# A change to a kernel

A Trainium2 kernel in Tile. Each change is traced through the code before it is run; then its result is given, and at the end why.

## The inputs

From the reference program:

~~~python
D_MODEL = 1024
BATCH = 1
SEQ = 2048
DEPTH = 1
D_PLE = 256
GRID_W = 64
D_NA = D_MODEL // 2
NA_HEADS = 8
NA_HEAD_DIM = D_NA // NA_HEADS
NA_WIN_H = 8
NA_WIN_W = 16
NA_QBLOCK_W = 16
NA_KBLOCK_W = 32
NA_BIAS_H = 2 * NA_WIN_H - 1
NA_BIAS_W = 2 * NA_WIN_W - 1
D_ML = D_MODEL - D_NA
ML_HEADS = 4
ML_HEAD_DIM = D_ML // ML_HEADS
ML_CONV = 5
ML_CHUNK = 128
N_GATES = 4 * ML_HEADS
D_IN = 3 * D_NA + 4 * D_ML + N_GATES
D_MIX = D_NA + D_ML
N_GROUPS = 4
EXPERTS_PER_GROUP = 8
N_EXPERTS = N_GROUPS * EXPERTS_PER_GROUP
TOP_K = 2
D_EXPERT = 512
MOE_BLOCK = 128
EPS = 1e-6
NEG_INF = -1e30
kernel_name = 'hybrid_na2d_mlstm_hmoe_encoder'
_drawn_inputs = setup_inputs
def setup_inputs(seed: int = 0) -> dict:
    key = jax.random.key(seed)
    ks = jax.random.split(key, 26)
    f32 = jnp.float32
    def nrm(k, shape, scale):
        return jax.random.normal(k, shape, f32) * scale
    def gain(k, shape):
        return 1.0 + nrm(k, shape, 0.02)
    f_bias = jnp.linspace(3.0, 6.0, ML_HEADS, dtype=f32)
    b_gate = jnp.concatenate([
        nrm(ks[2], (DEPTH, ML_HEADS), 0.1),
        f_bias + nrm(ks[3], (DEPTH, ML_HEADS), 0.1),
        nrm(ks[4], (DEPTH, ML_HEADS), 0.1),
        f_bias + nrm(ks[5], (DEPTH, ML_HEADS), 0.1)], axis=-1)
    return {
        'x': nrm(ks[0], (BATCH, SEQ, D_MODEL), 1.0),
        'p': nrm(ks[1], (DEPTH, BATCH, SEQ, D_PLE), 1.0),
        'w_in': nrm(ks[6], (DEPTH, D_MODEL, D_IN), D_MODEL ** -0.5),
        'b_gate': b_gate,
        'conv_w': nrm(ks[7], (DEPTH, ML_CONV, 2 * D_ML), ML_CONV ** -0.5),
        'conv_b': nrm(ks[8], (DEPTH, 2 * D_ML), 0.02),
        'rpb': nrm(ks[9], (DEPTH, NA_HEADS, NA_BIAS_H, NA_BIAS_W), 0.1),
        'g_na': gain(ks[10], (DEPTH, D_NA)),
        'g_ml': gain(ks[11], (DEPTH, D_ML)),
        'w_out': nrm(ks[12], (DEPTH, D_MIX, D_MODEL), D_MIX ** -0.5),
        'g_mix': gain(ks[13], (DEPTH, D_MODEL)),
        'g_moe': gain(ks[14], (DEPTH, D_MODEL)),
        'w_route_group': nrm(ks[15], (DEPTH, D_MODEL, N_GROUPS), D_MODEL ** -0.5),
        'b_route_group': nrm(ks[16], (DEPTH, N_GROUPS), 0.01),
        'w_route_expert': nrm(ks[17], (DEPTH, D_MODEL, N_EXPERTS), D_MODEL ** -0.5),
        'b_route_expert': nrm(ks[18], (DEPTH, N_EXPERTS), 0.01),
        'w_exp_gate': nrm(ks[19], (DEPTH, N_EXPERTS, D_MODEL, D_EXPERT), D_MODEL ** -0.5),
        'w_exp_up': nrm(ks[20], (DEPTH, N_EXPERTS, D_MODEL, D_EXPERT), D_MODEL ** -0.5),
        'w_exp_down': nrm(ks[21], (DEPTH, N_EXPERTS, D_EXPERT, D_MODEL), D_EXPERT ** -0.5),
        'g_ple': gain(ks[22], (DEPTH, D_MODEL)),
        'w_ple': nrm(ks[23], (DEPTH, D_PLE, D_MODEL), D_PLE ** -0.5),
        'w_ple_gate': nrm(ks[24], (DEPTH, D_MODEL, D_MODEL), D_MODEL ** -0.5),
        'g_final': gain(ks[25], (D_MODEL,)),
    }
def setup_inputs(seed=0):
    import zlib
    import numpy as np
    out = dict(_drawn_inputs(seed))
    spreads = {}
    factors = {'conv_b': 5.146,
     'g_na': 8.677,
     'g_ml': 16.028,
     'b_route_group': 29.642,
     'b_route_expert': 15.853,
     'g_ple': 64.0,
     'g_final': 7.855,
     'g_moe': 4.965}
    for name, (base, spread) in spreads.items():
        noise = np.random.default_rng([zlib.crc32(name.encode()), seed]).standard_normal(out[name].shape)
        drawn = base * np.exp(spread * noise) if base else spread * noise
        out[name] = jnp.asarray(drawn.astype(out[name].dtype))
    for name, factor in factors.items():
        out[name] = (out[name] * factor).astype(out[name].dtype)
    return out
~~~

## The kernel

This version passes the check below. Parts that the changes do not touch are left out, as marked.

~~~python
import math
from contextlib import ExitStack
import concourse.bass as bass
import concourse.tile as tile
from concourse import mybir
from concourse._compat import with_exitstack
F32 = mybir.dt.float32
R32 = mybir.dt.float32r
BF16 = mybir.dt.bfloat16
I32 = mybir.dt.int32
AF = mybir.ActivationFunctionType
OP = mybir.AluOpType
# ... lines 13 to 15 left out
S = 2048
D = 1024
# ... lines 18 to 20 left out
def bcast_rows(ap, n, parts=128, off=0):
    return bass.AP(tensor=ap.tensor, offset=ap.offset + off, ap=[[0, parts], [1, n]])
# ... lines 23 to 29 left out
):
# ... lines 31 to 34 left out
    dpool = ctx.enter_context(tc.tile_pool(name="scratch", bufs=1, space=DRAM))
    cpool = ctx.enter_context(tc.tile_pool(name="consts", bufs=1))
# ... lines 37 to 41 left out
    vm_s = dpool.tile([S, 512], F32, name="vm_s")
# ... lines 43 to 56 left out
    def tok(c):
        return slice(c * 128, c * 128 + 128)
    def rsqrt(pool, ss, n, w):
# ... lines 60 to 67 left out
        for _ in range(3):
# ... lines 69 to 80 left out
    def split(hi, lo, src, sc=1.0):
        nc.scalar.activation(hi, src, AF.Copy, scale=sc)
        if isinstance(sc, float) and sc == 1.0:
            nc.vector.tensor_tensor(lo, src, hi.bitcast(F32), op=OP.subtract)
        else:
            nc.vector.scalar_tensor_tensor(lo, src, sc, hi.bitcast(F32), op0=OP.mult, op1=OP.subtract)
    def sb(stack, name, bufs, side=None):
        return stack.enter_context(tc.tile_pool(name=name, bufs=bufs, side=side, reuse_waits="tile"))
    def psb(stack, name, bufs, side=None):
        return stack.enter_context(tc.tile_pool(name=name, bufs=bufs, space=PSUM, side=side, reuse_waits="tile"))
# ... lines 91 to 95 left out
    kn_s = dpool.tile([S, 512], F32, name="kn_s")
    cb_s = dpool.tile([16, 128, 516], F32, name="cb_s")
# ... lines 98 to 100 left out
    KC0 = (0, 8, 24, 32)
    CT = (0, 1, 1, 2)
    RB = ((0, 0, 12, 0), (8, 4, 16, -4), (16, 12, 16, -4), (24, 20, 12, -4))
    u_c = cpool.tile([128, 8, 16], F32, name="u_c")
# ... lines 105 to 111 stand in the diff
        j2 = gp.tile([128, 128], I32, name="j2", tag="g_b")
        nc.gpsimd.iota(j2, pattern=[[1, 128]], base=-127, channel_multiplier=1)
        nc.vector.tensor_scalar(rev, j2, 0.0, None, op0=OP.is_equal)
        nc.vector.memset(ones, 1.0)
        def T(nm, tag=None):
            return gp.tile([128, 128], F32, name=nm, tag=tag or nm)
        def P(shape):
            return gps.tile(shape, F32, name="gps", tag="mm")
# ... lines 120 to 127 left out
        yield
# ... lines 129 to 132 left out
        nc.scalar.activation(e, e, AF.Exp, scale=-1.0)
# ... lines 134 to 152 left out
        yield
        yield
        yield
# ... lines 156 to 182 left out
        nc.scalar.activation(gd, gd, AF.Exp, scale=-1.0)
        dg = T("g_dg", "lf")
        nc.vector.tensor_scalar(dg, ident, wi[:, 127:128], None, op0=OP.mult)
        yield
        yield
        ps = P([128, 128])
        nc.tensor.matmul(ps, ones, dg, start=True, stop=True)
        nc.vector.tensor_copy(dcb.rearrange("p g c -> p (g c)"), ps)
# ... lines 191 to 196 left out
        for src, dst in ((u, u_c), (ws, ws_c), (gd, gd_c)):
            t = turned(src)
            yield
# ... lines 200 to 204 left out
        for src, dst in ((nm, nm_s), (wi, wi_s)):
            t = turned(src)
            yield
# ... lines 208 to 211 left out
    def na_phase(wk, psc):
        v_r = v_s.rearrange("(r c) d -> r c d", c=64)
        qhs, kls = [], []
        for i in range(2):
# ... lines 216 to 223 stand in the diff
        def prep(u):
            pr, hg, h, j = units[u]
            K0 = 12 * pr
            if h % 8 == 0 and j == 0:
                for i in range(2):
                    nc.gpsimd.dma_start(kls[i][64:128, :], na_bad[pr])
            if h % 4 == 0 and j == 0:
                vL = []
                for rg in range(5):
# ... lines 233 to 246 stand in the diff
                ksl = slice(K0 * 64, K0 * 64 + 1280)
                kh = kh_s[h, :, ksl]
                nc.gpsimd.dma_start(kd, bass.AP(tensor=kh.tensor, offset=kh.offset,
                                                ap=[[0, 2], [S, 64], [1, 1280]]))
                nc.gpsimd.dma_start(kl[0:64, :], kl_s[h, :, ksl])
                bt = wk.tile([128, 528], F32, name="bt")
                nc.sync.dma_start(bt, bass.AP(tensor=rp_s.tensor, offset=rp_s.offset + h * 128 * RW + 255,
                                              ap=[[RW, 128], [1, 528]]))
                cur["k"] = kd, kl, bt
            r0 = RB[pr * 2 + j][0]
            qt = wk.tile([128, 512], R32, name="qt")
# ... lines 258 to 260 left out
            mn = wk.tile([128, 4], F32, name="mn", bufs=3)
            sm = wk.tile([128, 4], F32, name="sm", bufs=3)
            return cur["k"] + (cur["v"], cur["o"][j], qt, qh, mn, sm)
        def score(u, cb, t):
            pr, hg, h, j = units[u]
            kd, kl, bt, vL, o_all, qt, qh, mn, sm = t
# ... lines 267 to 276 left out
            pt = wk.tile([128, 512], F32, name="pt", tag="pt", bufs=3)
# ... lines 278 to 280 left out
            nc.scalar.activation(pt[:, :n], pt[:, :n], AF.Exp, bias=mn[:, cb:cb + 1], scale=-1.0,
                                 accum_out=sm[:, cb:cb + 1])
            return pt
        def turn_p(u, cb, pt):
            pr, hg, h, j = units[u]
# ... lines 286 to 289 left out
            pT = wk.tile([128, 4, 128], F32, name="pT")
# ... lines 291 to 295 left out
        def weigh_v(u, cb, pT, t, po):
            pr, hg, h, j = units[u]
            kd, kl, bt, vL, o_all, qt, qh, mn, sm = t
# ... lines 299 to 302 left out
            for c in range(nch):
                nc.tensor.matmul(po[:, cb, :], pT[:, c, :], vL[rl // 4 + c][cb][:, hc:hc + 64],
                                 start=(c == 0), stop=(c == nch - 1))
            if cb == 3:
                rs = wk.tile([128, 4, 1], F32, name="rs")
                nc.vector.reciprocal(rs[:, :, 0], sm)
                nc.vector.tensor_tensor(o_all[:, :, hc:hc + 64], po, rs.to_broadcast([128, 4, 64]), op=OP.mult)
                if h % 4 == 3:
                    finish(o_all, r0, hg)
        def steps():
# ... lines 313 to 315 left out
            for i in range(n + 2):
# ... lines 317 to 321 left out
                yield
                if 1 <= i <= n:
                    u, cb = divmod(i - 1, 4)
                    Q[i - 1] = turn_p(u, cb, P.pop(i - 1))
                if 2 <= i:
# ... lines 327 to 329 left out
                    weigh_v(u, cb, Q.pop(i - 2), T[u], O[u])
                    if cb == 3:
                        del T[u], O[u]
        def finish(o_all, r0, hg):
            ss = wk.tile([128, 4, 4], F32, name="ss_o")
            for cp in range(2):
                sq = wk.tile([128, 8, 64], F32, name="sq_o", tag="pt", bufs=3)
                nc.scalar.activation(sq.rearrange("p a b -> p (a b)"),
                                     o_all[:, cp * 2:cp * 2 + 2, :].rearrange("p a b -> p (a b)"), AF.Square)
                nc.vector.tensor_reduce(ss[:, cp * 2:cp * 2 + 2, :].rearrange("p a b -> p (a b)"), sq,
                                        axis=AX.X, op=OP.add)
            r = rsqrt(wk, ss.rearrange("p a b -> p (a b)"), 64, 16)
# ... lines 342 to 353 stand in the diff
            pass
    def pull(g, n=1):
        for _ in range(n):
            if next(g, self_) is self_:
                return False
        return True
    self_ = object()
    wo = ExitStack()
    na = ExitStack()
    with ExitStack() as ph:
        apool = sb(ph, "a_act", 2)
        epool = sb(ph, "a_ev", 2)
        pmm = psb(ph, "a_mm", 3)
        gml = epool.tile([128, 512], F32, name="gml", bufs=1)
        cw = epool.tile([128, CONV, 8], F32, name="cw", bufs=1)
        cb_ = epool.tile([128, 8], F32, name="cb_", bufs=1)
        tail = epool.tile([128, 8, 4], F32, name="tail", bufs=1)
        wpools = []
        def load_w(c0, w, sc=1.0):
            wpool = wpools[-1]
            pieces = []
            for k0 in range(0, 8, 2):
                raw = wpool.tile([128, 2, w], F32, name="w_raw", tag="w_raw", bufs=3)
                nc.sync.dma_start(raw, w_in[k0 * 128:(k0 + 2) * 128, c0:c0 + w].rearrange("(k p) c -> p k c", p=128))
                hi = wpool.tile([128, 2, w], R32, name="w_hi", tag="w_hi")
                lo = wpool.tile([128, 2, w], R32, name="w_lo", tag="w_lo")
                split(hi, lo, raw, sc)
                pieces.append((hi, lo))
            return pieces
        aT = {}
        def norm_tile(xpool, ptp, b, t):
            if t == 0:
                aT[b] = tuple(apool.tile([128, 8, 512], R32, name=n_, tag=n_) for n_ in ("a_hi", "a_lo"))
            hi, lo = aT[b]
            r0 = b * 512 + t * 128
            xt = xpool.tile([128, D], F32, name="xt", bufs=3)
            nc.sync.dma_start(xt, x[r0:r0 + 128, :])
            xn = xpool.tile([128, D], F32, name="xn")
            if r0 == 0:
                nc.sync.dma_start(gm, bcast_rows(g_mix, D))
            r = rms_scale(xpool, xt, D, xn)
            nc.vector.scalar_tensor_tensor(xn, xt, r, gm, op0=OP.mult, op1=OP.mult)
            for k0 in (0, 4):
                tp = ptp.tile([128, 4, 128], F32, name="tp")
                for k in range(4):
                    nc.tensor.transpose(tp[:, k, :], xn[:, (k0 + k) * 128:(k0 + k + 1) * 128], ident)
                split(hi[:, k0:k0 + 4, t * 128:(t + 1) * 128], lo[:, k0:k0 + 4, t * 128:(t + 1) * 128], tp)
        def norm_block(xpool, ptp, b):
            for t in range(4):
                norm_tile(xpool, ptp, b, t)
        def group(ps, pairs):
            n = len(pairs)
            cols, c = 0, ps.shape[1]
            for i, (l_, r_) in enumerate(pairs):
                nc.tensor.matmul(ps, l_, r_, start=(i == 0), stop=(i == n - 1))
                cols += c
                if cols >= FILL and i < n - 1:
                    cols = 0
                    yield
        def col_group(W, ct, b):
            hi, lo = aT[b]
            ps = pmm.tile([128, 512], F32, name="mm")
            sl = slice(ct * 128, ct * 128 + 128)
            pairs = []
            for k in range(8):
                wh, wl = (w_[:, k % 2, sl] for w_ in W[k // 2])
                pairs += [(wh, hi[:, k, :]), (wh, lo[:, k, :]), (wl, hi[:, k, :])]
            yield from group(ps, pairs)
            return ps
        def row_group(W, w, b, t):
            hi, lo = aT[b]
            ps = pmm.tile([128, 512], F32, name="mm")
            sl = slice(t * 128, t * 128 + 128)
            pairs = []
            for k in range(8):
                wh, wl = (w_[:, k % 2, :w] for w_ in W[k // 2])
                pairs += [(hi[:, k, sl], wh), (hi[:, k, sl], wl), (lo[:, k, sl], wh)]
            yield from group(ps[:, :w], pairs)
            return ps
        def do_qk(W, u, b, pool, is_k):
            for ct in range(2):
                h0 = u * 4 + ct * 2
                ps = yield from col_group(W, ct, b)
                eh = pool.tile([128, 512], R32, name="eh")
                el = pool.tile([128, 512], R32, name="el")
                if is_k:
                    split(eh, el, ps)
                else:
                    perm = "p (c i j) -> p i c j"
                    split(eh.rearrange(perm, c=4, i=8), el.rearrange(perm, c=4, i=8),
# ... lines 444 to 450 left out
                yield
        def do_v(W, u, b, ts=range(4)):
            for t in ts:
                ps = yield from row_group(W, 256, b, t)
                ev = epool.tile([128, 512], F32, name="ev")
                nc.scalar.activation(ev[:, :256], ps[:, :256], AF.Copy)
# ... lines 457 to 465 stand in the diff
                nv = max(0, min(512 - c0, 260))
                no = max(0, min(1024 - c0, 260)) - nv
                if nv:
                    nc.scalar.activation(ev[:, :nv], ps[:, :nv], AF.Copy)
                    nc.scalar.dma_start(vm_s[tok(tt), c0:c0 + nv], ev[:, :nv])
                if no:
                    oc = c0 + nv - 512
                    eo = ev[:, nv:nv + no]
                    nc.scalar.activation(eo, ps[:, nv:nv + no], AF.Tanh, scale=0.5)
                    nc.vector.scalar_tensor_tensor(eo, eo, 1.0, gml[:, oc:oc + no], op0=OP.add, op1=OP.mult)
                    nc.gpsimd.dma_start(so_s[tok(tt), oc:oc + no], eo)
                if u == 3:
                    gp = ps[:, 244:260].rearrange("p (d i h) -> p d i h", d=2, i=2)
                    bv = bg.rearrange("p (d i h) -> p d i h", d=2, i=2)
                    for d, cc in ((0, tt), (1, 15 - tt)):
                        nc.vector.tensor_tensor(g_i[:, d, :, cc], gp[:, d, 0, :], bv[:, d, 0, :], op=OP.add)
                        nc.vector.tensor_tensor(g_f[:, d, :, cc], gp[:, d, 1, :], bv[:, d, 1, :], op=OP.add)
                yield
        held = []
        def natural_k(left=0):
            while len(held) > left:
                h, t0, n, acc = held.pop(0)
                for j0 in (0, 512):
                    m = min(n - j0, 512)
                    if m <= 0:
                        continue
                    full, rest = divmod(m, 128)
                    tp = pmm.tile([128, 4, 128], F32, name="mm")
                    kt = epool.tile([128, 4, 128], F32, name="ev")
                    for j in range(0, m, 128):
                        w = min(128, m - j)
                        nc.tensor.transpose(tp[0:w, j // 128, :], acc[:, j0 + j:j0 + j + w], ident)
                    hs = slice(h * 128, h * 128 + 128)
                    r0 = t0 + j0
                    if full:
                        nc.scalar.activation(kt[:, :full, :], tp[:, :full, :], AF.Copy)
                        nc.scalar.dma_start(kn_s[r0:r0 + full * 128, hs].rearrange("(j p) e -> p j e", p=128),
                                            kt[:, :full, :])
                    if rest:
                        nc.scalar.activation(kt[0:rest, full, :], tp[0:rest, full, :], AF.Copy)
                        nc.scalar.dma_start(kn_s[r0 + full * 128:r0 + m, hs], kt[0:rest, full, :])
        def do_mqk(W, u, b):
            for ct in range(2):
                c = u * 2 + ct
                z = epool.tile([128, 520], F32, name="z")
                o0 = 2 if b == 0 else 4
                if b == 0:
                    nc.vector.memset(z[:, 0:2], 0.0)
                else:
                    nc.vector.tensor_copy(z[:, 0:4], tail[:, c, :])
# ... lines 516 to 528 stand in the diff
                                                   op0=OP.mult, op1=OP.add)
                nc.scalar.activation(z[:, :n], acc[:, :n], AF.Tanh)
                if c < 4:
                    nc.vector.tensor_scalar(z[:, :n], z[:, :n], 1.0, 128.0 ** -0.5, op0=OP.add, op1=OP.mult)
                    nc.vector.tensor_tensor(acc[:, :n], acc[:, :n], z[:, :n], op=OP.mult)
                else:
                    nc.vector.scalar_tensor_tensor(acc[:, :n], z[:, :n], 1.0, acc[:, :n], op0=OP.add, op1=OP.mult)
                nc.gpsimd.dma_start(qk_s[c * 128:c * 128 + 128, t0:t0 + n], acc[:, :n])
                if c >= 4:
# ... lines 538 to 544 stand in the diff
            def unit(kind, u):
                if kind == "q":
                    return load_w(u * 256, 256, 0.125), lambda W, b: do_qk(W, u, b, xpool, False)
                if kind == "k":
                    return load_w(512 + u * 256, 256), lambda W, b: do_qk(W, u, b, xpool, True)
                if kind == "v":
                    return load_w(1024 + u * 256, 256), lambda W, b: do_v(W, u, b)
                if kind == "g":
                    return load_w(2560 + u * 260, 260), lambda W, b: do_vog(W, u, b)
                return load_w(1536 + u * 256, 256), lambda W, b: do_mqk(W, u, b)
            def run(units, blocks):
                us = [unit(*u) for u in units]
                for b in blocks:
                    for W, f in us:
                        drain(f(W, b))
            def late(units, blocks):
                us = [unit(*units[0])]
                for i in range(len(units)):
                    if i + 1 < len(units):
                        us.append(unit(*units[i + 1]))
                    W, f = us[i]
# ... lines 566 to 572 stand in the diff
                for u in range(2):
                    drain(do_v(Wv[u], u, 0, (t,)))
            Wq = unit("q", 0)
            norm_block(xpool, ptp, 1)
            drain(Wq[1](Wq[0], 0))
# ... lines 578 to 583 stand in the diff
            nc.sync.dma_start(cb_, conv_b[0].rearrange("(c p) -> p c", p=128))
            for t_ in (gml, cw, cb_):
                nc.vector.tensor_scalar(t_, t_, 0.5, None, op0=OP.mult)
            rt = xpool.tile([8, 26, 32], F32, name="xt", bufs=3)
            nc.vector.memset(rt, 0.0)
            nc.sync.dma_start(rt[:, 5:20, 0:31], rpb[0])
            for i in range(8):
                nc.sync.dma_start(bass.AP(tensor=rp_s.tensor, offset=rp_s.offset + i * (16 * RW + 32),
                                          ap=[[128 * RW, 8], [RW + 1, 16], [1, 832]]),
# ... lines 593 to 619 stand in the diff
    w2 = cpool.tile([128, 16], F32, name="w2")
    lcs = ExitStack()
    lc = sb(lcs, "l_c", 1)
    with ExitStack() as ph:
        lw = sb(ph, "l_w", 2)
        pqk = psb(ph, "l_qk", 1)
        pst = psb(ph, "l_st", 2)
        io = lc.tile([128, 128], F32, name="io")
# ... lines 628 to 633 stand in the diff
            nc.vector.tensor_scalar(m[:, 0, :], ji, 0.0, NEG, op0=op, op1=OP.mult)
            mk.append(m.to_broadcast([128, 4, 128]))
        gmo = lc.tile([128, D], F32, name="gmo")
        nc.sync.dma_start(gmo, bcast_rows(g_moe, D))
# ... lines 638 to 681 stand in the diff
            kT = lw.tile([128, 4, 128], F32, name="kT")
            nc.sync.dma_start(kT, qv[:, 4:8, tok(c)])
            qk = pqk.tile([128, 4, 128], F32, name="qk")
            for h in range(4):
                nc.tensor.matmul(qk[:, h, :], kT[:, h, :], qT[:, h, :], start=True, stop=True)
            out_ = []
            for d in range(2):
                cc = c if d == 0 else 15 - c
                bc = lw.tile([128, 4, 128], F32, name="bc")
                nc.sync.dma_start(bc, bass.AP(tensor=nm_s.tensor, offset=nm_s.offset + (d * 64 + cc) * 128,
                                              ap=[[0, 128], [2048, 4], [1, 128]]))
                qw = lw.tile([128, 4, 128], F32, name="qw", bufs=4)
                nc.sync.dma_start(qw, bass.AP(tensor=wi_s.tensor, offset=wi_s.offset + (d * 64 + cc) * 128,
                                              ap=[[0, 128], [2048, 4], [1, 128]]))
                nc.gpsimd.tensor_tensor(bc, bc, mk[d], op=OP.add)
                nc.gpsimd.tensor_tensor(qw, qw, qT, op=OP.mult)
                E = lw.tile([128, 4, 128], F32, name="E", bufs=4)
                for h in range(4):
                    nc.scalar.activation(E[:, h, :], bc[:, h, :], AF.Exp, bias=u_c[:, d * 4 + h, cc:cc + 1])
                nc.vector.tensor_tensor(E, qk, E, op=OP.mult)
# ... lines 702 to 736 stand in the diff
        for k in range(8):
            raw = lw.tile([128, D], F32, name="wo_raw", tag="tT", bufs=1)
# ... lines 739 to 745 stand in the diff
        pmm = psb(ph, "l_mm", 3)
        def mix(c, d, hf, Eq, v1, Cd):
            cc = c if d == 0 else 15 - c
            E, qw = Eq
            dn = lw.tile([128, 4], F32, name="dn")
            for hp_ in range(2):
                nd = pnd.tile([128, 2, 129], F32, name="nd", tag="nd")
                for j in range(2):
                    h = hp_ * 2 + j
                    nc.tensor.matmul(nd[:, j, :], E[:, h, :], v1[:, h, :], start=True, stop=False)
                    nc.tensor.matmul(nd[:, j, :], qw[:, h, :], Cd[:, h, :], start=False, stop=True)
                dv = dn[:, hp_ * 2:hp_ * 2 + 2]
                gv = gd_c[:, d * 4 + hp_ * 2:d * 4 + hp_ * 2 + 2, cc]
# ... lines 759 to 761 left out
                for j in range(2):
                    h = hp_ * 2 + j
                    src = nd[:, j, 0:128]
                    if d == 0:
                        nc.scalar.activation(hf[:, h, :], src, AF.Copy, scale=dn[:, h:h + 1])
# ... lines 767 to 769 left out
        def head_norm(hf, so):
            ss = lw.tile([128, 4], F32, name="ss_m")
            sq = lw.tile([128, 128], F32, name="sq_m", bufs=1)
            for h in range(4):
                nc.scalar.activation(sq, hf[:, h, :], AF.Square, accum_out=ss[:, h:h + 1])
            r = rsqrt(lw, ss, 128, 4)
# ... lines 776 to 778 left out
        def turn(c, hf):
            yn = lw.tile([128, 512], F32, name="yn")
            nc.sync.dma_start(yn, yn_s[tok(c), :])
            yh = lw.tile([128, 8, 128], R32, name="yh")
            yl = lw.tile([128, 8, 128], R32, name="yl")
            for k0 in (0, 4):
                ty = pmm.tile([128, 4, 128], F32, name="mm")
# ... lines 786 to 788 left out
                split(yh[:, k0:k0 + 4, :], yl[:, k0:k0 + 4, :], ty)
            return yh, yl
        def project(c2, yh, yl, hx):
            ps = pmm.tile([128, 512], F32, name="mm")
# ... lines 793 to 809 left out
                tp = pmm.tile([128, 4, 128], F32, name="mm")
# ... lines 811 to 815 left out
            lg = pmm.tile([128, 36], F32, name="mm")
# ... lines 817 to 826 left out
        og = lc.tile([128, 16, 4], F32, name="og")
        sm = [lc.tile([128, 16], F32, name=f"sm{j}") for j in range(6)]
        def tt(o, a, b_, op):
            nc.vector.tensor_tensor(o, a, b_, op=op)
        def be(ap, n=32, c=16):
            return ap.rearrange("p (o e) -> p o e", o=1).to_broadcast([128, c, n])
        def top_two(ca, cb):
            nb = cb - ca
            cc = slice(ca, cb)
            def b3(ap, n):
                return ap[:, cc].rearrange("p (c o) -> p c o", o=1).to_broadcast([128, nb, n])
            def red(o, src, op):
                nc.vector.tensor_reduce(o[:, cc], src[:, cc], axis=AX.X, op=op)
            def first_max(m, ix, eq, src, n):
                e_ = eq[:, cc]
                red(m, src, OP.max)
                tt(e_, src[:, cc], b3(m, n), OP.is_lt)
# ... lines 844 to 847 left out
            g_, e_, f_ = gl[:, cc], el[:, cc], el2[:, cc]
            tt(g_, logit[:, cc, 0:4], be(br[:, 0:4], 4, nb), OP.add)
            tt(e_, logit[:, cc, 4:36], be(br[:, 4:36], 32, nb), OP.add)
            first_max(gm_, ix, og, gl, 4)
            tt(g_, g_, b3(gm_, 4), OP.subtract)
            nc.scalar.activation(g_, g_, AF.Exp)
            red(gs, gl, OP.add)
            nc.vector.tensor_scalar(og[:, cc], og[:, cc], 1.0, 1e30, op0=OP.subtract, op1=OP.mult)
            tt(e_.rearrange("p c (g k) -> p c g k", g=4), e_.rearrange("p c (g k) -> p c g k", g=4),
               og[:, cc].rearrange("p c (g o) -> p c g o", o=1).to_broadcast([128, nb, 4, 8]), OP.add)
            first_max(m1, ix, oh1, el, 32)
            nc.vector.scalar_tensor_tensor(f_, oh1[:, cc], NEG, e_, op0=OP.mult, op1=OP.add)
            first_max(m2, ix, oh2, el2, 32)
            tt(oh[:, cc], oh1[:, cc], oh2[:, cc], OP.add)
# ... lines 862 to 864 left out
            m1, m2, gs, zs = m1[:, cc], m2[:, cc], gs[:, cc], zs[:, cc]
# ... lines 866 to 868 left out
            tt(m2, m2, zs, OP.mult)
            tt(m1, m2, zs, OP.add)
            nc.vector.reciprocal(m1, m1)
            nc.vector.reciprocal(gs, gs)
# ... lines 873 to 879 stand in the diff
                if 0 <= c1 < 16:
                    Eqs, (v1, Cb, kn, so) = s0.pop(c1)
# ... lines 882 to 892 stand in the diff
                    s1[c1] = hf
                if 0 <= c2 < 16:
                    s2[c2] = turn(c2, s1.pop(c2))
                if 0 <= c3 < 16:
                    yh, yl = s2.pop(c3)
                    hx = lw.tile([128, D], F32, name="hx")
                    nc.sync.dma_start(hx, x[tok(c3), :])
                    project(0, yh, yl, hx)
                if 0 <= c4 < 16:
                    hx4, r4 = s3.pop(c4)
                    tT = turn_t(hx4)
                if i < 16:
                    s0[i] = scores(i), sides(i)
                if 0 <= c3 < 16:
                    project(1, yh, yl, hx)
                    s3[c3] = norm_t(c3, hx)
# ... lines 909 to 912 left out
    wo.close()
    if stop <= 3:
        return
    idx = cpool.tile([128, NT], I32, name="idx")
    dst = cpool.tile([128, NT], I32, name="dst")
    eid = cpool.tile([1, 32], I32, name="eid")
    oid = cpool.tile([1, NOV], I32, name="oid")
    novr = cpool.tile([1, 1], I32, name="novr")
    with ExitStack() as ph:
        pp = sb(ph, "p_w", 2, "right")
        pps = psb(ph, "p_ps", 2)
        rp = sb(ph, "r_w", 1, "right")
        rps = psb(ph, "r_ps", 1)
# ... lines 926 to 1047 left out
            tp = pps.tile([128, 2, 128], F32, name="ptp")
# ... lines 1049 to 1055 left out
                ps = pps.tile([128, 512], F32, name="pmm")
# ... lines 1057 to 1067 left out
    with ExitStack() as ph:
        NPC = 14
        wp = ph.enter_context(tc.tile_pool(name="m_w", reuse_waits="tile", bufs=NPC))
        pgu = ph.enter_context(tc.tile_pool(name="m_gu", reuse_waits="tile", bufs=4, space=PSUM))
        ptr = ph.enter_context(tc.tile_pool(name="m_tr", reuse_waits="tile", bufs=2, space=PSUM))
        py = ph.enter_context(tc.tile_pool(name="m_y", reuse_waits="tile", bufs=2, space=PSUM))
# ... lines 1074 to 1078 left out
        def piece(src, sc=1.0):
            raw = wp.tile([128, D], F32, name="m_raw", tag="m_raw", bufs=4)
            nc.sync.dma_start(raw.rearrange("p (k c) -> p k c", k=src.shape[1]), src)
            hi = wp.tile([128, D], R32, name="m_hi", tag="m_hi")
            lo = wp.tile([128, D], R32, name="m_lo", tag="m_lo")
# ... lines 1084 to 1089 left out
        def turn_in(pool, src, n, nm, bufs, out_):
            hi = pool.tile([128, n, 128], R32, name=nm + "h", bufs=bufs)
            lo = pool.tile([128, n, 128], R32, name=nm + "l", bufs=bufs)
# ... lines 1093 to 1099 left out
        def transposed(pool, src, n, nm, bufs):
            out_ = []
            drain(turn_in(pool, src, n, nm, bufs, out_))
# ... lines 1103 to 1114 left out
        with tc.tile_pool(name="m_x", reuse_waits="tile", bufs=2) as mp:
# ... lines 1116 to 1141 left out
            def down(h_, weights, ds_, side=None, again=False):
# ... lines 1143 to 1147 left out
                    ps_y = py.tile([128, 512], F32, name="py")
                    prod([(ps_y, hh, hl)], weights, 1024, c2 * 512)
                    nc.scalar.activation(yo[:, c2 * 512:c2 * 512 + 512], ps_y, AF.Copy)
                st = nc.gpsimd.indirect_dma_start(
# ... lines 1152 to 1171 left out
            with tc.For_i(0, nov) as j:
# ... lines 1173 to 1180 left out
                drain(turn_x(gather([ox]), xs))
# ... lines 1182 to 1184 left out
                us = banks(xs)
# ... lines 1186 to 1196 left out
            with tc.manual_schedule(engines={mybir.EngineType.PE}):
                xs = []
                drain(turn_x(xg0, xs))
                last = None
                for n, r in enumerate(order + [None]):
# ... lines 1202 to 1240 left out
                    else:
                        wup = pieces(w_exp_up, ev)
                        us = banks(xs)
# ... lines 1244 to 1246 left out
                        drain(tx)
# ... lines 1248 to 1252 left out
        ep = ph.enter_context(tc.tile_pool(name="e_x", reuse_waits="tile", bufs=2))
# ... lines 1254 to 1324 left out
def kernel(**inputs):
# ... lines 1326 to 1329 left out
    for name, a in host_arrays(inputs).items():
        arrays[f"in_{name}_dram"] = a
        args.append(nc.dram_tensor(f"in_{name}_dram", a.shape, mybir.dt.from_np(a.dtype), kind="ExternalInput").ap())
    args.append(nc.dram_tensor("out_0_dram", (1, S, D), F32, kind="ExternalOutput").ap())
# ... lines 1334 to 1337 left out
~~~

## The check

Each version is built for the chip and then run in the instruction-level simulator with its race detector on. The run must end, and the outputs must be finite and agree with the reference within bounds. A version can fail by a data race, a semaphore race, a deadlock, NaN or inf, wrong values, a read of memory that it has not written, or a refusal by the build. The simulator fills memory that was never written with NaN and refuses most reads of bytes that still belong to an earlier tile. Tile gives a tile its slot at its first write; tiles of one tag take their slots in the order in which the code first writes them, while other ready work may be reordered; a deadlock over slots is found when the kernel is built. The race detector takes semaphore waits and drains, with what follows from them, as order. Queue order serves between TensorE's matmuls and transposes, except in the row-tile case below; on another engine it does not order a compute instruction's write after an earlier compute instruction's read, whatever the distance. It also counts as data races, when nothing orders them, two engines on one PSUM bank and 32-partition quadrant, reads included; two matmuls from different row tiles of one tiling mode into one bank and quadrant; and two Pool instructions in which different Q7 cores both read or both write the same 16 partitions, the cores being counted from each operand's start partition. A wait on an engine's compute instruction covers its earlier compute instructions. Most reads of SBUF or PSUM bytes last written under another tensor's name are refused, padding included.

## Change 1, to the kernel above

~~~diff
--- before.py
+++ after.py
@@ -105,7 +105,6 @@
     ws_c = cpool.tile([128, 8, 16], F32, name="ws_c")
     gd_c = cpool.tile([128, 8, 16], F32, name="gd_c")
     dcb = cpool.tile([128, 8, 16], F32, name="dcb")
-    logit = cpool.tile([128, 16, 36], F32, name="logit")
     rev = cpool.tile([128, 128], F32, name="rev")
     ones = cpool.tile([128, 128], F32, name="ones")
     def gate_prep(gp, gps):
@@ -216,8 +215,6 @@
             qhs.append(wk.tile([128, 512], R32, name=f"qh{i}", bufs=1))
             kls.append(wk.tile([128, 1280], R32, name=f"kl{i}", bufs=1))
             nc.gpsimd.dma_start(qhs[i][64:128, :], na_hot[i])
-        gna = wk.tile([128, 512], F32, name="gna", bufs=1)
-        nc.sync.dma_start(gna, bcast_rows(g_na, 512))
         units = [(pr, hg, h, j) for pr in range(2) for hg in range(2) for h in range(hg * 4, hg * 4 + 4)
                  for j in range(2)]
         cur = {}
@@ -233,14 +230,14 @@
                     r_ = K0 + 4 * rg
                     vL.append([])
                     for cb in range(4):
-                        t = wk.tile([128, 256], F32, name="vL", tag="vL", bufs=22)
+                        t = wk.tile([128, 256], F32, name="vL", tag="vL", bufs=20)
                         nc.sync.dma_start(t, v_r[r_:r_ + 4, KC0[cb]:KC0[cb] + 32, hg * 256:hg * 256 + 256])
                         vL[-1].append(t)
                 cur["v"] = vL
                 cur["o"] = {}
             if h % 4 == 0:
                 cur["o"] = dict(cur["o"])
-                cur["o"][j] = wk.tile([128, 4, 256], F32, name="o_all", bufs=3)
+                cur["o"][j] = wk.tile([128, 4, 256], F32, name="o_all", bufs=2)
             if j == 0:
                 kd = wk.tile([128, 1280], R32, name="kd")
                 kl = kls[h % 2]
@@ -342,12 +339,52 @@
             rv = r.rearrange("p (a o) -> p a o", o=1).to_broadcast([128, 16, 64])
             ov = o_all.rearrange("p a (b d) -> p (a b) d", d=64)
             nc.vector.tensor_tensor(ov, ov, rv, op=OP.mult)
-            g_ = gna[:, hg * 256:hg * 256 + 256].rearrange("p (o d) -> p o d", o=1).to_broadcast([128, 4, 256])
-            nc.gpsimd.tensor_tensor(o_all, o_all, g_, op=OP.mult)
             for cb in range(4):
                 nc.gpsimd.dma_start(yv[r0:r0 + 8, cb * 16:cb * 16 + 16, hg * 256:hg * 256 + 256], o_all[:, cb, :])
         yv = yn_s.rearrange("(r c) d -> r c d", c=64)
         return steps()
+    def load_vm(pool, c, n):
+        v1 = pool.tile([128, 4, 129], F32, name="v1", bufs=n)
+        nc.sync.dma_start(v1[:, :, 0:128], vm_s[tok(c), :].rearrange("p (h e) -> p h e", h=4))
+        nc.vector.memset(v1[:, :, 128:129], 1.0)
+        return v1
+    def load_kn(pool, c, n):
+        kn = pool.tile([128, 4, 128], F32, name="kn", bufs=n)
+        nc.sync.dma_start(kn, kn_s[tok(c), :].rearrange("p (h e) -> p h e", h=4))
+        return kn
+    def new_state(psp, tag, d, cc, C, Cn, kn, vw, hps=(0, 1)):
+        for hp in hps:
+            st = psp.tile([128, 2, 129], F32, name="st", tag=tag)
+            for j in range(2):
+                h = hp * 2 + j
+                nc.tensor.matmul(st[:, j, :], kn[:, h, :], vw[:, h, :], start=True, stop=True)
+            for j in range(2):
+                h = hp * 2 + j
+                nc.vector.scalar_tensor_tensor(Cn[:, h, :], C[:, h, :], dcb[:, d * 4 + h, cc:cc + 1], st[:, j, :],
+                                               op0=OP.mult, op1=OP.add)
+    def state(pool, n):
+        return pool.tile([128, 4, 129], F32, name="Cn", tag="C", bufs=n)
+    def zero_state(pool, n):
+        C = state(pool, n)
+        nc.vector.memset(C, 0.0)
+        return C
+    def backward(pool, psp, tag):
+        C = zero_state(pool, 2)
+        kn = load_kn(pool, 15, 2)
+        for c in range(15, -1, -1):
+            nc.gpsimd.dma_start(cb_s[c], C.rearrange("p h e -> p (h e)"))
+            if c:
+                v1 = load_vm(pool, c, 1)
+                kx = load_kn(pool, c - 1, 2) if c > 1 else None
+                yield
+                vw = pool.tile([128, 4, 129], F32, name="vw", bufs=1)
+                for h in range(4):
+                    nc.scalar.activation(vw[:, h, :], v1[:, h, :], AF.Copy, scale=ws_c[:, 4 + h, 15 - c:16 - c])
+                Cn = state(pool, 2)
+                new_state(psp, tag, 1, 15 - c, C, Cn, kn, vw, (0,))
+                yield
+                new_state(psp, tag, 1, 15 - c, C, Cn, kn, vw, (1,))
+                C, kn = Cn, kx
     FILL = 8 * 512
     def drain(g):
         for _ in g:
@@ -457,9 +494,9 @@
                 r0 = b * 512 + t * 128
                 nc.scalar.dma_start(v_s[r0:r0 + 128, u * 256:u * 256 + 256], ev[:, :256])
                 yield
-        def do_vog(W, u, b):
+        def do_vog(W, u, b, ts=range(4)):
             c0 = u * 260
-            for t in range(4):
+            for t in ts:
                 ps = yield from row_group(W, 260, b, t)
                 ev = epool.tile([128, 512], F32, name="ev")
                 tt = b * 4 + t
@@ -516,13 +553,13 @@
                 if b == 3:
                     nc.vector.memset(z[:, 516:518], 0.0)
                 ps = yield from col_group(W, ct, b)
-                natural_k()
+                natural_k(1)
                 nc.scalar.activation(z[:, o0:o0 + 512], ps, AF.Copy)
                 if b < 3:
                     nc.vector.tensor_copy(tail[:, c, :], z[:, o0 + 508:o0 + 512])
                 n = (510, 512, 512, 514)[b]
                 t0 = 0 if b == 0 else b * 512 - 2
-                acc = epool.tile([128, 520], F32, name="acc")
+                acc = epool.tile([128, 520], F32, name="acc", bufs=3)
                 nc.scalar.activation(acc[:, :n], z[:, 0:n], AF.Identity, bias=cb_[:, c:c + 1], scale=cw[:, 0, c:c + 1])
                 for j in range(1, CONV):
                     nc.vector.scalar_tensor_tensor(acc[:, :n], z[:, j:j + n], cw[:, j, c:c + 1], acc[:, :n],
@@ -538,7 +575,7 @@
                     held.append((c - 4, t0, n, acc))
                 yield
         with ExitStack() as p0:
-            wpools.append(sb(p0, "a_w0", 12))
+            wpools.append(sb(p0, "a_w0", 8))
             xpool = sb(p0, "a_x", 2)
             ptp = psb(p0, "a_tp", 2)
             gm = xpool.tile([128, D], F32, name="gm", bufs=1)
@@ -566,7 +603,11 @@
                     for b in blocks:
                         yield from f(W, b)
             norm_tile(xpool, ptp, 0, 0)
-            Wv = [unit("v", 0)[0], unit("v", 1)[0]]
+            p00 = ExitStack()
+            Wv = [unit("v", 0)[0]]
+            wpools.append(sb(p00, "a_w2", 4))
+            Wv.append(unit("v", 1)[0])
+            wpools.pop()
             for t in range(4):
                 if t:
                     norm_tile(xpool, ptp, 0, t)
@@ -578,6 +619,7 @@
             for u in range(2):
                 drain(do_v(Wv[u], u, 1))
             drain(Wq[1](Wq[0], 1))
+            p00.close()
             nc.sync.dma_start(gml, bcast_rows(g_ml, 512))
             for j in range(CONV):
                 nc.sync.dma_start(cw[:, j, :], conv_w[0, j].rearrange("(c p) -> p c", p=128))
@@ -593,27 +635,44 @@
                                   rt.rearrange("h (o a) b -> h o (a b)", o=1).to_broadcast([8, 16, 832]))
             for u in (("q", 1), ("k", 0), ("k", 1), ("m", 0), ("m", 1), ("m", 2), ("m", 3), ("g", 0), ("g", 1)):
                 run([u], (0, 1))
-            run([("g", 2), ("g", 3)], (0, 1))
+            us = [unit("g", u) for u in (2, 3)]
+            for W, f in us:
+                drain(f(W, 0))
+            for t in range(4):
+                drain(do_vog(us[0][0], 2, 1, (t,)))
+                norm_tile(xpool, ptp, 2, t)
             natural_k()
-            norm_block(xpool, ptp, 2)
-            norm_block(xpool, ptp, 3)
-            run([("q", 0), ("q", 1)], (2, 3))
-            for u in (("k", 0), ("k", 1), ("v", 0), ("v", 1)):
+            drain(us[1][1](us[1][0], 1))
+            us = [unit("k", u) for u in (0, 1)]
+            t = 0
+            for W, f in us:
+                for _ in f(W, 2):
+                    if t < 4:
+                        norm_tile(xpool, ptp, 3, t)
+                        t += 1
+            for W, f in us:
+                drain(f(W, 3))
+            for u in (("q", 0), ("q", 1), ("v", 0), ("v", 1)):
                 run([u], (2, 3))
         gw = sb(ph, "g_w", 1)
         wpools.append(sb(ph, "a_w1", 6))
         nas = na_phase(sb(na, "n_w", 2, "right"), psb(na, "n_sc", 2, "right"))
         with tc.manual_schedule(engines={mybir.EngineType.PE}):
-            fill = late([("g", 3), ("g", 0), ("g", 1), ("g", 2)] + [("m", u) for u in (2, 3, 0, 1)], (2, 3))
+            fill = late([("g", 3), ("m", 2), ("m", 3), ("g", 0), ("g", 1), ("g", 2), ("m", 0), ("m", 1)], (2, 3))
             gate = gate_prep(gw, pmm)
+            bw = backward(sb(ph, "b_w", 1), pmm, "mm")
             n = 0
             while pull(fill):
                 pull(nas)
                 if n >= 20:
                     pull(gate)
+                if n >= 80:
+                    pull(bw)
                 n += 1
+            print("slices", n)
             drain(gate)
             natural_k()
+            drain(bw)
     if stop <= 2:
         return
     w1 = cpool.tile([128, 16], F32, name="w1")
@@ -628,6 +687,7 @@
         nc.gpsimd.iota(io, pattern=[[1, 128]], base=0, channel_multiplier=0, allow_small_or_imprecise_dtypes=True)
         oh1 = lc.tile([128, 16, 32], F32, name="oh1")
         oh2 = lc.tile([128, 16, 32], F32, name="oh2")
+        logit = lc.tile([128, 16, 36], F32, name="logit")
         mk = []
         for d, op in ((0, OP.is_lt), (1, OP.is_gt)):
             m = lc.tile([128, 1, 128], F32, name=f"mk{d}")
@@ -638,44 +698,17 @@
         wr = lc.tile([128, 8, 36], F32, name="wr")
         nc.sync.dma_start(wr[:, :, 0:4], w_route_group[0].rearrange("(k p) g -> p k g", p=128))
         nc.sync.dma_start(wr[:, :, 4:36], w_route_expert[0].rearrange("(k p) g -> p k g", p=128))
+        gnc = lc.tile([128, 4], F32, name="gnc")
+        nc.sync.dma_start(gnc, g_na.rearrange("o (k p) -> p (o k)", p=128))
         gmc = lc.tile([128, 8], F32, name="gmc")
         nc.sync.dma_start(gmc, g_moe.rearrange("o (k p) -> p (o k)", p=128))
         nc.vector.tensor_tensor(wr, wr, gmc.rearrange("p (k o) -> p k o", o=1).to_broadcast([128, 8, 36]), op=OP.mult)
         qv = qk_s.rearrange("(h p) s -> p h s", p=128)
-        def load_vm(c):
-            v1 = lw.tile([128, 4, 129], F32, name="v1", bufs=3)
-            nc.sync.dma_start(v1[:, :, 0:128], vm_s[tok(c), :].rearrange("p (h e) -> p h e", h=4))
-            nc.vector.memset(v1[:, :, 128:129], 1.0)
-            return v1
-        def weigh(d, cc, v1, act=False):
+        def weigh(d, cc, v1):
             vw = lw.tile([128, 4, 129], F32, name="vw")
-            if act:
-                for h in range(4):
-                    nc.scalar.activation(vw[:, h, :], v1[:, h, :], AF.Copy, scale=ws_c[:, d * 4 + h, cc:cc + 1])
-                return vw
             wv = ws_c[:, d * 4:d * 4 + 4, cc:cc + 1]
             nc.gpsimd.tensor_tensor(vw, v1, wv.to_broadcast([128, 4, 129]), op=OP.mult)
             return vw
-        def new_state(d, cc, C, Cn, kn, vw, hps=(0, 1)):
-            for hp in hps:
-                st = pst.tile([128, 2, 129], F32, name="st")
-                for j in range(2):
-                    h = hp * 2 + j
-                    nc.tensor.matmul(st[:, j, :], kn[:, h, :], vw[:, h, :], start=True, stop=True)
-                for j in range(2):
-                    h = hp * 2 + j
-                    nc.vector.scalar_tensor_tensor(Cn[:, h, :], C[:, h, :], dcb[:, d * 4 + h, cc:cc + 1], st[:, j, :],
-                                                   op0=OP.mult, op1=OP.add)
-        def state():
-            return lw.tile([128, 4, 129], F32, name="Cn", tag="C", bufs=3)
-        def zero_state():
-            C = state()
-            nc.vector.memset(C, 0.0)
-            return C
-        def load_kn(c):
-            kn = lw.tile([128, 4, 128], F32, name="kn", bufs=3)
-            nc.sync.dma_start(kn, kn_s[tok(c), :].rearrange("p (h e) -> p h e", h=4))
-            return kn
         def scores(c):
             qT = lw.tile([128, 4, 128], F32, name="qT")
             nc.sync.dma_start(qT, qv[:, 0:4, tok(c)])
@@ -702,35 +735,20 @@
                 out_.append((E, qw))
             return out_
         def sides(c):
-            v1 = load_vm(c)
+            v1 = load_vm(lw, c, 3)
             Cb = lw.tile([128, 4, 129], F32, name="Cb")
             nc.sync.dma_start(Cb, cb_s[c].rearrange("p (h e) -> p h e", h=4))
-            kn = load_kn(c)
+            kn = load_kn(lw, c, 3)
             so = lw.tile([128, 4, 128], F32, name="so")
             nc.sync.dma_start(so, so_s[tok(c), :].rearrange("p (h e) -> p h e", h=4))
             return v1, Cb, kn, so
+        s0, s1, s2, s3 = {}, {}, {}, {}
         with tc.manual_schedule(engines={mybir.EngineType.PE}):
-            s0, s1, s2, s3 = {}, {}, {}, {}
-            C = zero_state()
-            ld = {c: (load_kn(c), load_vm(c)) for c in (15, 14, 13)}
-            pull(nas, 6)
-            for c in range(15, -1, -1):
-                nc.gpsimd.dma_start(cb_s[c], C.rearrange("p h e -> p (h e)"))
-                if c > 2:
-                    ld[c - 3] = load_kn(c - 3), load_vm(c - 3)
-                if c:
-                    kn, v1 = ld.pop(c)
-                    vw = weigh(1, 15 - c, v1, True)
-                    pull(nas)
-                    Cn = state()
-                    new_state(1, 15 - c, C, Cn, kn, vw, (0,))
-                    pull(nas)
-                    new_state(1, 15 - c, C, Cn, kn, vw, (1,))
-                    C = Cn
-                if c == 2:
-                    E0 = scores(0)
-            s0[0] = E0, sides(0)
-            drain(nas)
+            n = 0
+            while pull(nas):
+                n += 1
+                if n == 8:
+                    s0[0] = scores(0), sides(0)
         na.close()
         wopool = sb(wo, "wo", 2, "right")
         his, los = [], []
@@ -739,7 +757,7 @@
             nc.sync.dma_start(raw, w_out[0, k * 128:(k + 1) * 128, :])
             hi = wopool.tile([128, D], R32, name="wo_hi", bufs=8)
             lo = wopool.tile([128, D], R32, name="wo_lo", bufs=8)
-            split(hi, lo, raw)
+            split(hi, lo, raw, gnc[:, k:k + 1] if k < 4 else 1.0)
             his.append(hi)
             los.append(lo)
         pnd = psb(ph, "l_nd", 2)
@@ -873,7 +891,7 @@
             tt(m1, m1, gs, OP.mult)
             tt(w1[:, cc], zs, m1, OP.mult)
             tt(w2[:, cc], m2, m1, OP.mult)
-        C = zero_state()
+        C = zero_state(lw, 3)
         with tc.manual_schedule(engines={mybir.EngineType.PE}):
             for i in range(1, 20):
                 c1, c2, c3, c4 = i - 1, i - 2, i - 3, i - 4
@@ -882,11 +900,11 @@
                     hf = lw.tile([128, 4, 128], F32, name="hf")
                     if c1 < 15:
                         vw = weigh(0, c1, v1)
-                        Cn = state()
-                        new_state(0, c1, C, Cn, kn, vw, (0,))
+                        Cn = state(lw, 3)
+                        new_state(pst, "st", 0, c1, C, Cn, kn, vw, (0,))
                     mix(c1, 0, hf, Eqs[0], v1, C)
                     if c1 < 15:
-                        new_state(0, c1, C, Cn, kn, vw, (1,))
+                        new_state(pst, "st", 0, c1, C, Cn, kn, vw, (1,))
                         C = Cn
                     mix(c1, 1, hf, Eqs[1], v1, Cb)
                     head_norm(hf, so)
~~~

### Trace

1. Hunks in order.
 - `logit` leaves `cpool`, and a later hunk puts it in `lc`.
 - `gna` and its multiply go; `vL` goes from 22 to 20 buffers, `o_all` from 3 to 2.
 - `load_vm`, `load_kn`, `new_state`, `state` and `zero_state` take a pool; `backward` is a new generator that reads `kn_s` and `vm_s` and writes `cb_s`.
 - `do_vog` gains `ts`.
 - `natural_k()` in `do_mqk` becomes `natural_k(1)`, and `acc` gets 3 buffers.
 - `a_w0` goes from 12 to 8 buffers, with a temporary pool `a_w2`.
 - Blocks 2 and 3 are normalised between groups, and `k` runs before `q`.
 - `late` has a new order, and `bw` is pulled from n >= 80.
 - The l phase loses its backward loop; `gnc` scales the first four pieces of `w_out`.
 - Forward calls use the new signatures.

2. `logit`. It is created in `lc` before `top_two` uses it, and `lc` is opened before that phase. The printed uses all come later. Closed.

3. `vL` at 20 buffers. One set is 5 x 4 = 20 tiles. Does a new set need slots that are still read? At a change of `hg` after a unit of pr=0, the last unit has row `(8, 4, 16, -4)`, so 4 chunks, and steps cb=2 and cb=3 may still hold 8 tiles. That leaves 12 free slots now and 14 before, both short of 20, so late loads waited for `weigh_v` in both versions. The `bt` load needs no `vL` slot and may be scheduled ahead of the waiting loads. The prefetch lines of `steps` are left out, so no cycle can be shown here.

4. `o_all` at 2. The j=0 tile finishes at h%4==3, j=0, four steps before the j=1 tile does. The next group's j=0 tile is first written at its own cb==3, after that finish. Two slots alternate correctly.

5. `g_na` folded into `w_out`. The gain is per column of `yn`, which is a row of `w_out`. `gnc[p, k]` is g_na[k*128+p], matching row k*128+p of piece k<4. `split` gives an AP scale to `activation` and to `scalar_tensor_tensor`; both take a [128,1] operand in SBUF. The value is right.

6. Weight slots in `a_w0`. Each unit takes 4 pieces. v0 and q0 fill 8; v1 sits in `a_w2`, closed by `p00.close()` after its last `do_v`. Pairs (g2, g3) and (k0, k1) each hold 8. Nothing holds 9 at once.

7. Activations in `a_act`, 2 slots. `norm_tile(..., 2, 0)` takes block 0's slot after both g units have read block 0. Block 3 takes block 1's slot after `drain(us[1][1](us[1][0], 1))`. Both orders hold.

8. `acc` with 3 buffers. `natural_k(1)` leaves 1 held and the current one makes 2; after the append 2 are held, and the next allocation needs a third at most. This fits. `held` now ends each m3 unit with two entries, though, where it used to end with one.

9. Slice counts of `fill`. A column group has 24 matmuls of 512 columns with FILL = 4096, so it yields at i=7 and i=15, plus one at the end: 3. An m unit over two blocks is 2 x 2 x 3 = 12. A row group of width 260 reaches 4160 at i=15 and yields once, plus one at the end: 2. A g unit over two blocks is 2 x 4 x 2 = 16. Cumulative in the new order: g3 16, m2 28, m3 40, g0 56, g1 72, g2 88, m0 100, m1 112.

10. `nas` has 32 units x 4 = 128 items, so 130 steps. After 112 pulls 18 remain, so `n == 8` is reached and `s0[0]` is set. Closed.

11. When is `kn_s` complete? `held.append((c - 4, t0, n, acc))` runs only for c >= 4, in m2 (heads 0, 1) and m3 (heads 2, 3). At the last trip of m3, block 3, ct=1, `held` is [(head 3, block 2), (head 2, block 3)]. `natural_k(1)` writes the first and leaves the second; then (head 3, block 3) is appended. Held after slice 40: heads 2 and 3 of block 3, t0 = 1534, n = 514.

12. Does anything flush these before slice 80? g0, g1 and g2 call `do_vog`, which has no `natural_k`. The body of `late` that is printed has only `yield from f(W, b)`. The next `natural_k(1)` is in m0, after slice 88, and it writes only head 2 because one entry stays. m0 and m1 have c < 4 and append nothing, so head 3 stays held until the plain `natural_k()` after `drain(gate)`.

13. The reader. At n = 80 the first `pull(bw)` runs `load_kn(pool, 15, 2)`, a DMA of `kn_s[1920:2048, 0:512]`, then `load_kn(pool, 14, 2)`. Columns 256:512 of those rows have no earlier write: in code order the writes for heads 2 and 3 come later. Tile orders a later write after an earlier read; it cannot make the read wait for data that the code writes afterwards. The chunks 13 and 12 follow at about n = 82 and 84, still ahead of m0. For head 3 the whole backward pass, about 31 pulls from 80 to 111, is over before the flush.

14. Was this so before? The old backward loop ran after the final `natural_k()`, in the l phase. The move removed that order, and `natural_k(1)` lengthened the delay. The counts of step 9 rest on printed lines only.

15. Other inputs of `bw`. `vm_s` columns 0:512 come from g0 and g1, done by slice 72. `ws_c` and `dcb` come from `gate`, pulled from n = 20 on, with 60 pulls against a short list of yields. These are written in time. PSUM tag "mm" has 3 slots and `new_state` frees its tile within one pull, so the open fill group does not block it.

16. Space. `b_w` adds 2x2048 + 2064 + 2064 + 2x2064 = 12352 bytes before padding to 32 and `acc` 2080; `gna`, `vL`, `o_all` and `logit` give back 2048 + 2048 + 4096 + 2304 = 10496. The net growth is about 4000 bytes, and the full total cannot be formed from the printed lines. A refusal remains possible but unsupported.

17. Weighing. The certain fault is the load of `kn_s` rows 1920 to 2047, heads 2 and 3, before any write of them. It is met on every schedule. Those bytes hold the simulator's NaN fill. The read of unwritten memory comes first, so the forecast is that failure, with NaN as its nearest alternative label.

Verdict before the run: it reads memory that it has not written, or goes out of bounds (chance of passing: 4 in 100).

### Result

The version produced NaN or inf.

~~~text
NonfiniteError: kn_s_80 has 32768 nan elements, 50%
~~~

## Trying a fix

Step 13 found this, with steps 11 and 12: `load_kn(pool, 15, 2)` reads 128 x 512 = 65536 elements of `kn_s`, and the 256 columns of heads 2 and 3, 128 x 256 = 32768, are unwritten. That is the message's 50%.

~~~diff
--- before.py
+++ after.py
@@ -667,4 +667,6 @@
                 if n >= 20:
                     pull(gate)
+                if n == 80:
+                    natural_k()
                 if n >= 80:
                     pull(bw)
~~~

At n = 80 units m2 and m3 are complete, so the flush writes both held entries before `bw` issues its first load, and later m units append nothing for keys. Its transposes rotate through the three "mm" slots beside at most one open fill group, with no added space. The remaining risk is a fault in the l phase that the NaN hid, or a slot wait between the new transposes and left-out gate lines. Both weigh lightly. Chance of passing: 84 in 100.

The patched version passed the check.

The run confirms that the patched version passes the check; it was not run on a chip. The patch cures the fault: both held entries are traced as writes of `kn_s` before `bw` traces its first load. It adds one flush and takes back no line of the change. The first loads of keys must now wait for stores issued in the same trip. The code shows no other printed place to mend.

## Why change 1 failed

The deciding rule is that Tile derives dependencies from the accesses traced so far, so a read can only wait for a write traced earlier. It is the ordering rule that step 13 applies; the NaN fill is the simulator's stated behaviour.

Before the change the backward loop stood in the l phase, behind every flush, which protected its loads.

A chip would be harmed (not run): the load would take whatever the scratch held and carry it into `cb_s`.

The trace in hindsight. The place was right, the kind of failure was not. Steps 9, 11, 12 and 13 decided it. Step 17 is false in "The read of unwritten memory comes first, so the forecast is that failure": the check reported NaN, which the step named only as the alternative. Step 13 does not name chunk 11, loaded at n = 86, whose rows 1534 and 1535 were still held for heads 2 and 3. Step 3 rested on left-out lines of `steps`, and step 16 on a total that cannot be formed. The patched version keeps `vL` at 20, `o_all` at 2 and the new pools, and it builds and passes, which settles both doubts.

To carry over. When a consumer of a DRAM scratch tensor is moved into a loop beside a producer that holds its writes back, count the slice at which each held entry is flushed and compare it with the first load that reads rows of that entry. An order that standing behind every flush gave is lost by the move.
